# A change to a kernel

A Trainium2 kernel in raw Bass. Each change is traced through the code before it is run; then its result is given, and at the end why.

## The inputs

From the reference program:

~~~python
D_MODEL = 2048
BATCH = 1
SEQ = 256
DEPTH = 1
ATT_HEAD_DIM = 128
ATT_HEADS_PER_GROUP = 8
DILATION_GROUPS = ((128, 1), (512, 4), (2048, 16))
N_ATT_GROUPS = len(DILATION_GROUPS)
ATT_GROUP_WIDTH = ATT_HEADS_PER_GROUP * ATT_HEAD_DIM
ROPE_DIM = ATT_HEAD_DIM // 4
ROPE_THETA = 500000.0
ATT_BLOCK = 128
RET_HEADS = 8
RET_QK_DIM = D_MODEL // 16
RET_V_DIM = 2 * RET_QK_DIM
RET_CHUNK = 128
RET_ROT_BASE = 10000.0
N_EXPERT_GROUPS = 4
EXPERTS_PER_GROUP = 8
N_EXPERTS = N_EXPERT_GROUPS * EXPERTS_PER_GROUP
TOP_K = 2
EXPERT_HIDDEN = D_MODEL // 4
MOE_BLOCK = 128
ALPHA = (2.0 * DEPTH) ** 0.25
BETA = (8.0 * DEPTH) ** -0.25
LN_EPS = 1e-5
NEG_INF = -1e30
IN_SPLITS = (N_ATT_GROUPS * ATT_GROUP_WIDTH,) * 3 + (RET_HEADS * RET_QK_DIM,) * 2 + (RET_HEADS * RET_V_DIM,) * 2 + (D_MODEL,) * 2
IN_WIDTH = sum(IN_SPLITS)
kernel_name = "hybrid_dilated_attn_retention_hmoe_deepnorm"
_drawn_inputs = setup_inputs
def setup_inputs(seed: int = 0) -> dict:
    key = jax.random.key(seed)
    ks = jax.random.split(key, 17)
    f32 = jnp.float32
    L, D = DEPTH, D_MODEL
    nrm = lambda k, shape, scale: jax.random.normal(k, shape, f32) * scale
    return {
        "x": nrm(ks[0], (BATCH, SEQ, D), 1.0),
        "positions": jnp.broadcast_to(jnp.arange(SEQ, dtype=jnp.int32), (BATCH, SEQ)),
        "w_in": nrm(ks[1], (L, D, IN_WIDTH), D ** -0.5),
        "w_branch_attn": nrm(ks[2], (L, ATT_GROUP_WIDTH, D), ATT_GROUP_WIDTH ** -0.5),
        "w_branch_ret": nrm(ks[3], (L, RET_HEADS * RET_V_DIM, D), (RET_HEADS * RET_V_DIM) ** -0.5),
        "w_out": nrm(ks[4], (L, D, D), BETA * D ** -0.5),
        "ln1_scale": 1.0 + nrm(ks[5], (L, D), 0.02),
        "ln1_bias": nrm(ks[6], (L, D), 0.02),
        "w_group_router": nrm(ks[7], (L, D, N_EXPERT_GROUPS), D ** -0.5),
        "b_group_router": nrm(ks[8], (L, N_EXPERT_GROUPS), 0.01),
        "w_expert_router": nrm(ks[9], (L, N_EXPERT_GROUPS, D, EXPERTS_PER_GROUP), D ** -0.5),
        "b_expert_router": nrm(ks[10], (L, N_EXPERT_GROUPS, EXPERTS_PER_GROUP), 0.01),
        "w_expert_gate": nrm(ks[11], (L, N_EXPERTS, D, EXPERT_HIDDEN), D ** -0.5),
        "w_expert_up": nrm(ks[12], (L, N_EXPERTS, D, EXPERT_HIDDEN), D ** -0.5),
        "w_expert_down": nrm(ks[13], (L, N_EXPERTS, EXPERT_HIDDEN, D), BETA * EXPERT_HIDDEN ** -0.5),
        "ln2_scale": 1.0 + nrm(ks[14], (L, D), 0.02),
        "ln2_bias": nrm(ks[15], (L, D), 0.02),
    }
def setup_inputs(seed=0):
    import zlib
    import numpy as np
    out = dict(_drawn_inputs(seed))
    spreads = {}
    factors = {'b_group_router': 18.636, 'b_expert_router': 8.0, 'ln2_scale': 7.768, 'ln2_bias': 7.664}
    for name, (base, spread) in spreads.items():
        noise = np.random.default_rng([zlib.crc32(name.encode()), seed]).standard_normal(out[name].shape)
        drawn = base * np.exp(spread * noise) if base else spread * noise
        out[name] = __import__('jax').numpy.asarray(drawn.astype(out[name].dtype))
    for name, factor in factors.items():
        out[name] = (out[name] * factor).astype(out[name].dtype)
    return out
~~~

## The kernel

This version passes the check below. Parts that the changes do not touch are left out, as marked.

~~~python
import math
from contextlib import ExitStack
import numpy as np
import concourse.bass as bass
from concourse import mybir
F32 = mybir.dt.float32
F32R = mybir.dt.float32r
I32 = mybir.dt.int32
ALU = mybir.AluOpType
ACT = mybir.ActivationFunctionType
AX_X = mybir.AxisListType.X
P = 128
SEQ = 256
TOK = SEQ // P
D = 2048
KD = D // P
CH = 512
# ... lines 18 to 27 left out
NE, NGRP, EPG = 32, 4, 8
HID = 512
KH = HID // P
ROWS = 64
ASSIGN = SEQ * 2
MORE = ASSIGN // ROWS
# ... lines 34 to 65 left out
READ = {c: TPC * c + TPC - 1 + LAG for c in range(NC)}
# ... lines 67 to 89 left out
KQ = 8
UNITS = 6
GU = 4
KB2 = KH // (UNITS - GU)
QS = KD // KQ
WR_LOADS = QS * (1 + NGRP) + 4
# ... lines 96 to 109 left out
C_END = C_MASK + KEYS
# ... lines 111 to 118 left out
def constants():
    t = np.arange(P)
    first = np.zeros((P, C_END), np.float32)
    col = C_MASK
    for tile in range(TOK):
        q = tile * P + t[:, None]
        k = np.arange((tile + 1) * P)[None, :]
        for window, dilation in GROUPS:
            ok = (k <= q) & (q - k <= window) & ((q - k) % dilation == 0)
            first[:, col:col + k.size] = np.where(ok, 0.0, NEG)
            col += k.size
    first[:, C_ID:C_ID + P] = np.eye(P)
    first[:, C_TRI:C_TRI + P] = t[:, None] <= t[None, :]
    inv_a = 500000.0 ** (-np.arange(0, 2 * ROT_A, 2) / (2 * ROT_A))
    inv_r = 10000.0 ** (-np.linspace(0.0, 1.0, ROT_R))
    first[:, C_INV:C_INV + NI] = np.concatenate([inv_a, inv_r])
    gamma = 1.0 - 2.0 ** (-5.0 - np.arange(HEADS))
    n = (np.arange(TOK)[None, :] * P + t[:, None]).astype(np.float64)
    for half in range(2):
        for tile in range(TOK):
            for h in range(HH):
                at = (half * TOK + tile) * HH + h
                g = gamma[half * HH + h]
                first[:, C_QS + at] = g ** n[:, tile]
                first[:, C_KS + at] = g ** -n[:, tile] * DH ** -0.5
# ... lines 144 to 149 left out
    route[:, R_ROW] = t % ROWS
    route[:, R_ID:R_ID + P] = np.eye(P)
    return first, route
def build(nc, x, positions, w_in, w_branch_attn, w_branch_ret, w_out, ln1_scale, ln1_bias,
# ... lines 154 to 213 left out
    Z = at("Z", 180, [TOK, D])
    XC = at("XC", 176, [TOK, CH])
    W = at("W", 80, [UNITS, 8 * CH])
# ... lines 217 to 219 left out
    XT = at("XT", 0, [KD, ASSIGN + ROWS])
# ... lines 221 to 269 left out
    ITAB = small("ITAB", [2 * MORE + 1 + NE], I32)
    XE = at("XE", 36, [KD, ROWS])
# ... lines 272 to 274 left out
    HT = at("HT", 46, [KH, ROWS])
    YH = at("YH", 48, [2 * CH], F32R)
    YL = at("YL", 72, [2 * CH], F32R)
# ... lines 278 to 283 left out
    HITW = at("HITW", 70, [2, SEQ])
    GS = at("GS", 76, [SEQ], F32R)
    YPR = at("YPR", 176, [2 * SEQ])
    WTR = at("WTR", 178, [2 * SEQ])
    BS2 = at("BS2", 78, [TOK, 4, 6])
    MV2 = at("MV2", 78.5, [TOK, 2])
# ... lines 290 to 292 left out
    WROW = at("WROW", 78.9, [1])
    PS = ctx.enter_context(nc.psum_tensor("PS", [P, 8, CH], F32))
# ... lines 295 to 297 left out
    def sem(name):
        return ctx.enter_context(nc.semaphore(name))
    raw_landed = [sem(f"raw_landed{i}") for i in range(RING)]
    hi_done, lo_done, tile_used = sem("hi_done"), sem("lo_done"), sem("tile_used")
    sums_read = sem("sums_read")
    x_landed = [sem(f"x_landed{q}") for q in range(4)]
    pos_landed, c_landed, m_landed = sem("pos_landed"), sem("c_landed"), sem("m_landed")
    x_turned, x_high, x_low, red_done, trig_done = (sem("x_turned"), sem("x_high"), sem("x_low"),
                                                    sem("red_done"), sem("trig_done"))
    nat_ready, rotated, g_used = sem("nat_ready"), sem("rotated"), sem("g_used")
    turned, turn_read = sem("turned"), sem("turn_read")
    scored, masked, exped = sem("scored"), sem("masked"), sem("exped")
    p_turned, pt_act, pt_dve, o_done, o_norm = (sem("p_turned"), sem("pt_act"), sem("pt_dve"),
                                                sem("o_done"), sem("o_norm"))
    r_scored, r_masked, r_done, r_stats, r_rstd, r_norm, r_turned, r_read = (
        sem("r_scored"), sem("r_masked"), sem("r_done"), sem("r_stats"), sem("r_rstd"),
        sem("r_norm"), sem("r_turned"), sem("r_read"))
    b_high, b_low, m_ready, m_turned, m_read = (sem("b_high"), sem("b_low"), sem("m_ready"),
                                                sem("m_turned"), sem("m_read"))
    y_read, xc_landed, z_done = sem("y_read"), sem("xc_landed"), sem("z_done")
    m_high, m_low = sem("m_high"), sem("m_low")
    rc_landed, wr_landed, ln_stats, ln_rstd, nmr_ready, zn_dve, zn_act = (
        sem("rc_landed"), sem("wr_landed"), sem("ln_stats"), sem("ln_rstd"), sem("nmr_ready"),
        sem("zn_dve"), sem("zn_act"))
    z_high, z_low, z_turned, x1_act, x1_dve, logits, lt_read, lt_turned = (
        sem("z_high"), sem("z_low"), sem("z_turned"), sem("x1_act"), sem("x1_dve"), sem("logits"),
        sem("lt_read"), sem("lt_turned"))
    placed, counts_read, diag_ready, row_sums, row_read = (sem("placed"), sem("counts_read"),
                                                           sem("diag_ready"), sem("row_sums"),
                                                           sem("row_read"))
    g_max, g_exp, v_diff, v_exp, assigned, counted, val_ready, row_done, table_ready = (
        sem("g_max"), sem("g_exp"), sem("v_diff"), sem("v_exp"), sem("assigned"), sem("counted"),
# ... lines 330 to 337 stand in the diff
    s1_landed, s2_landed, scaled, c_stats, c_rstd, rows_done, stored = (
        sem("s1_landed"), sem("s2_landed"), sem("scaled"), sem("c_stats"), sem("c_rstd"),
        sem("rows_done"), sem("stored"))
    x_rows = x.rearrange("b (t p) d -> p (b t) d", p=P)
    out_rows = out.rearrange("b (t p) d -> p (b t) d", p=P)
    w_in_k = w_in.rearrange("l (k p) n -> p (l k) n", p=P)
    w_a_k = w_branch_attn.rearrange("l (k p) n -> p (l k) n", p=P)
    w_r_k = w_branch_ret.rearrange("l (k p) n -> p (l k) n", p=P)
    w_o_k = w_out.rearrange("l (k p) n -> p (l k) n", p=P)
    gate_w = w_expert_gate.rearrange("l e (j p k) h -> p (l e) j (k h)", p=P, k=KQ)
    up_w = w_expert_up.rearrange("l e (j p k) h -> p (l e) j (k h)", p=P, k=KQ)
    down_w = w_expert_down.rearrange("l e (p u b) d -> p (l e) u (b d)", u=UNITS - GU, b=KB2)
    def channels(row, k):
        return row.rearrange("p (j c k) -> p j k c", j=QS, k=KQ)[:, k // KQ, k % KQ]
    def turn_index(kind, a, t=0):
        return next(n for n, (_, kd, b, u) in enumerate(TURNS) if (kd, b, u) == (kind, a, t))
    def load_tile(eng, tile, i, src):
        eng.wait_ge(lo_done, tile + 1)
        eng.dma_start(RAW[:, i % RING], src).then_inc(raw_landed[i % RING], 16)
    def split_high(act, tile, i, turn):
        act.wait_ge(raw_landed[i % RING], (turn + i // RING) * 16 + 16)
        act.wait_ge(tile_used, tile + 1)
        act.activation(WH[:, i % RING], RAW[:, i % RING], ACT.Copy).then_inc(hi_done, 1)
    def split_low(dve, tile, i):
        dve.wait_ge(hi_done, tile + 1)
        dve.tensor_tensor(WL[:, i % RING], RAW[:, i % RING], WH[:, i % RING].bitcast(F32),
                          ALU.subtract).then_inc(lo_done, 1)
    def multiply_tile(pe, tile, i, high, low, k0, bank, first, last):
        pe.wait_ge(lo_done, tile + RING + 1)
        for j in range(KT):
            for t in range(TOK):
                hs, ls = (s[:, k0 + j, t * P:(t + 1) * P] for s in (high, low))
                wh, wl = WH[:, i % RING, j], WL[:, i % RING, j]
                end = last and j == KT - 1
                pe.matmul(PS[:, bank + t], hs, wh, start=first and j == 0, stop=False)
                pe.matmul(PS[:, bank + t], hs, wl, start=False, stop=False)
                mm = pe.matmul(PS[:, bank + t], ls, wh, start=False, stop=end)
        mm.then_inc(tile_used, 1)
        return mm
    block = ctx.enter_context(nc.Block())
    @block.sync
    def _(sp):
        def load_x(q):
            sp.dma_start(XN[:, :, q * CH:(q + 1) * CH], x_rows[:, :, q * CH:(q + 1) * CH]).then_inc(x_landed[q], 16)
        sp.sem_inc(lo_done, RING)
        sp.dma_start(CST[:, 0:C_FIRST], consts[:, 0:C_FIRST]).then_inc(c_landed, 16)
        for half in range(2):
            for c, (_, _, col, step) in enumerate(CHUNKS):
                for i in range(TPC):
                    load_tile(sp, half * TILES + c * TPC + i, i,
                              w_in_k[:, KT * i:KT * i + KT, half * step + col:half * step + col + CH])
                    if half == 0 and c == 0:
                        if i < 4:
                            load_x(i)
                        if i == 3:
                            sp.dma_start(POSI[:], positions.rearrange("b (t p) -> p (b t)", p=P),
                                         allow_slow_non_contiguous=True).then_inc(pos_landed, 16)
# ... lines 395 to 410 stand in the diff
            load_tile(sp, T2 + n, n, (w_a_k if a else w_r_k)[:, KT * i:KT * i + KT, j * CH:(j + 1) * CH])
            if n in EARLY:
                if EARLY[n] == 0:
                    sp.wait_ge(y_read, 4)
                else:
                    sp.wait_ge(tile_used, T2 + RING)
                load_slot(0, 0, EARLY[n])
        for n in range(OUT):
            j, i = divmod(n, TPC)
            load_tile(sp, T3 + n, n, w_o_k[:, KT * i:KT * i + KT, j * CH:(j + 1) * CH])
            if n == 12:
                sp.wait_ge(m_low, KD)
                sp.dma_start(XC[:], x_rows[:, :, 0:CH]).then_inc(xc_landed, 16)
            if i == TPC - 2 and j:
                sp.wait_ge(z_done, j)
                sp.dma_start(XC[:], x_rows[:, :, j * CH:(j + 1) * CH]).then_inc(xc_landed, 16)
            if n == 11:
                sp.wait_ge(y_read, 8)
                sp.wait_ge(m_turned, 8)
                sp.dma_start(RC[:], route_consts).then_inc(rc_landed, 16)
                for j in range(QS):
                    ks = slice(KQ * j, KQ * j + KQ)
                    sp.dma_start(WR[:, ks, 0:NGRP],
                                 w_group_router.rearrange("l (j p k) g -> p (l j) k g", p=P, k=KQ)[:, j],
                                 allow_slow_non_contiguous=True).then_inc(wr_landed, 16)
                    for g in range(NGRP):
                        sp.dma_start(WR[:, ks, NGRP + EPG * g:NGRP + EPG * g + EPG],
                                     w_expert_router[:, g].rearrange("l (j p k) e -> p (l j) k e", p=P, k=KQ)[:, j],
                                     allow_slow_non_contiguous=True).then_inc(wr_landed, 16)
                for m, v in enumerate((ln1_scale, ln1_bias)):
                    sp.dma_start(LSB[:, m].rearrange("p (j k) -> p j k", k=KQ),
                                 v.rearrange("l (j p k) -> p (l j) k", p=P, k=KQ),
                                 allow_slow_non_contiguous=True).then_inc(wr_landed, 16)
                sp.dma_start(BR_B[:, 0:NGRP], b_group_router.broadcast_to((P, NGRP))).then_inc(wr_landed, 16)
                sp.dma_start(BR_B[:, NGRP:NGRP + NE], b_expert_router.rearrange("l g e -> l (g e)")
                             .broadcast_to((P, NE))).then_inc(wr_landed, 16)
            if n in LATE:
                if n == 10:
                    sp.wait_ge(y_read, 8)
                load_slot(0, 0, LATE[n])
# ... lines 451 to 458 stand in the diff
        sp.wait_ge(table_ready, 1)
        n_more = sp.value_load(ITAB[0:1, 2 * MORE:2 * MORE + 1], min_val=0, max_val=MORE)
        with sp.If(n_more > 0):
# ... lines 462 to 468 stand in the diff
            sp.dma_start(out_rows[:, t, c0:c0 + 2 * CH], Z[:, t, c0:c0 + 2 * CH]).then_inc(stored, 16)
        sp.wait_ge(stored, 16 * 2 * TOK)
# ... lines 471 to 477 stand in the diff
                pe.wait_ge(x_landed[b // 2], 16)
            if b >= X_BANKS:
                pe.wait_ge(x_low, b - X_BANKS + 1)
            for k in (2 * b, 2 * b + 1):
                for t in range(TOK):
                    c0 = (k % 2) * SEQ + t * P
                    mm = pe.transpose(PS[:, 2 + b % X_BANKS, c0:c0 + P], XN[:, t, k * P:(k + 1) * P], ident)
            mm.then_inc(x_turned, 1)
        turn_x(0)
        turn_x(1)
        def chunk_read(half, c):
            if c in NATS:
                pe.wait_ge(nat_ready, half * len(NATS) + NATS.index(c) + 1)
            else:
                pe.wait_ge(sums_read, half * NP + PLAIN.index(c) + 2)
        def att_scores(half, h):
            pe.wait_ge(turn_read, half * NT + turn_index("chunk", 2 * NG - 1, 1) + 2)
            if h:
                pe.wait_ge(o_norm, half * HH + h)
            for t in range(TOK):
                n = (t + 1) * P
                for g in range(NG):
                    dst = PS[:, S0, g * P:g * P + n] if t == 0 else (
                        PS[:, S1:S2 + 1].rearrange("p b n -> p (b n)")[:, g * n:(g + 1) * n])
                    mm = pe.matmul(dst, QT[:, g, h, t * P:(t + 1) * P], KTT[:, g, h, 0:n],
                                   start=True, stop=True)
            mm.then_inc(scored, 1)
        def att_turn(half, h):
# ... lines 506 to 641 left out
        for b in range(8):
            pe.wait_ge(zn_dve, 2 * (b // 4) + 2)
            pe.wait_ge(zn_act, 2 * (b // 4) + 2)
            for k in (2 * b, 2 * b + 1):
                for t in range(TOK):
                    c0 = (k % 2) * SEQ + t * P
                    mm = pe.transpose(PS[:, b, c0:c0 + P], channels(Z[:, t], k), rid)
# ... lines 649 to 658 left out
                               RC[p0:p0 + NR, R_ID + p0:R_ID + p0 + NR], start=True, stop=True)
        mm.then_inc(lt_turned, 1)
        pe.wait_ge(assigned, 1)
        pe.matmul(PS[:, 1, PL:PL + 2 * NE], upper, AC[:].rearrange("p t e -> p (t e)"), start=True, stop=False)
        pe.matmul(PS[:, 1, PL + NE:PL + 2 * NE], ones, AC[:, 0], start=False, stop=False)
        pe.matmul(PS[:, 1, PL:PL + 2 * NE], ones, CUM[:].rearrange("p t e -> p (t e)"), start=False,
                  stop=True).then_inc(placed, 1)
        pe.matmul(PS[:, 7, PST:PST + NE], ones, CUM[:, 0], start=True, stop=True)
        pe.matmul(PS[:, 7, PNS:PNS + NE], ones, AC[:, 0], start=True, stop=False)
        pe.matmul(PS[:, 7, PNS:PNS + NE], ones, AC[:, 1], start=False, stop=True).then_inc(counted, 1)
        def sort_rows(k):
            bank = 2 + k % 6
            if k >= 6:
                pe.wait_ge(xt_stored, k - 5)
            elif bank == 7:
                pe.wait_ge(counts_read, 1)
            for t in range(TOK):
                if k == 0:
                    pe.wait_ge(sel_ready, t + 1)
                    pe.wait_ge(z_low, t + 1)
                for part in (ZH, ZL):
                    mm = pe.matmul(PS[:, bank], channels(part[:, t], k), SEL[:, t],
                                   start=t == 0 and part is ZH, stop=t == 1 and part is ZL)
            mm.then_inc(xt_sums, 1)
        def gate_up(item, q, rows):
            for m in range(2):
                pe.wait_ge(w_landed[2 * q + m], item * 16 + 16)
            for j in range(KQ):
                k = KQ * q + j
# ... lines 688 to 695 stand in the diff
                mm = pe.transpose(PS[:, 1, b * ROWS:(b + 1) * ROWS],
# ... lines 697 to 704 stand in the diff
                    for m in range(2):
                        col = (b % KB2) * D + (2 * m + n) * CH
                        mm = pe.matmul(PS[m * ROWS:(m + 1) * ROWS, 2 + n], HT[:, b],
# ... lines 708 to 727 stand in the diff
                sort_rows(2 * c + 1)
            if c in (4, 8):
                pe.wait_ge(xt_stored, 2 * c)
                gate_up(0, c // 4 - 1, XT)
            if c in (5, 6):
                pe.wait_ge(diag_ready, 1)
                if c == 6:
                    pe.wait_ge(row_read, 1)
                pe.matmul(PS[:, 1], ones, DIAG[:, c - 5].rearrange("p a n -> p (a n)"), start=True,
                          stop=True).then_inc(row_sums, 1)
            if c == 7:
                pe.wait_ge(row_read, 2)
                pe.wait_ge(val_ready, 1)
                pe.matmul(PS[0:1, 1, 0:MORE], VAL[:, 0:1], rid[:, 0:MORE], start=True, stop=True)
# ... lines 742 to 762 stand in the diff
        act.sem_inc(sums_read, 1)
        act.sem_inc(turn_read, 1)
        def high_x(b):
            act.wait_ge(x_turned, b + 1)
            act.activation(XH[:, 2 * b:2 * b + 2].rearrange("p k n -> p (k n)"), PS[:, 2 + b % X_BANKS],
                           ACT.Copy).then_inc(x_high, 1)
        def read_chunk(half, c):
            kind, g, _, _ = CHUNKS[c]
            act.wait_ge(tile_used, half * TILES + TPC * (c + 1) + RING)
            src = PS[:, pair(half, c):pair(half, c) + 2]
            if c in NATS:
                before = [d for d in NATS if d < c]
                if before and before[-1] in ROTS:
                    act.wait_ge(turned, half * NT + turn_index("chunk", before[-1], 1) + 1)
                elif before:
                    act.wait_ge(g_used, half * len(GRS) + GRS.index(before[-1]) + 1)
                if kind == "gr":
                    act.activation(TH[:], src, ACT.Tanh, scale=0.5)
                act.activation(NAT[:], src, ACT.Copy).then_inc(nat_ready, 1)
            elif kind == "va":
                act.activation(VA[:, g], src, ACT.Copy).then_inc(sums_read, 1)
            elif kind == "vr":
                act.activation(VR[:, g], src, ACT.Copy).then_inc(sums_read, 1)
            else:
                dst = GT[:, half:half + 1, g // 2, :, (g % 2) * CH:(g % 2 + 1) * CH]
                act.activation(dst.rearrange("p o t n -> p (o t) n"), src, ACT.Tanh,
                               scale=0.5).then_inc(sums_read, 1)
        def read_turn(half, n, kind, a, t):
            act.wait_ge(turned, half * NT + n + 1)
# ... lines 792 to 875 left out
            if n in M_PAIRS:
                merged_high(M_PAIRS[n])
        act.wait_ge(nmr_ready, 1)
        for j in range(4):
            cols = slice(j * CH, (j + 1) * CH)
            act.activation(Z[:, 1, cols], Z[:, 1, cols], ACT.Identity, bias=NMR[:, 1:2],
                           scale=RSTD1[:, 1:2]).then_inc(zn_act, 1)
        act.wait_ge(wr_landed, 16 * WR_LOADS)
        for b in range(0, 8, 2):
            act.wait_ge(z_turned, b + 1)
            for k in (2 * b, 2 * b + 1):
                mm = act.activation(X1T[:, k], PS[:, b, (k % 2) * SEQ:(k % 2 + 1) * SEQ], ACT.Identity,
                                    bias=LSB[:, 1, k:k + 1], scale=LSB[:, 0, k:k + 1])
            mm.then_inc(x1_act, 1)
        act.wait_ge(zn_dve, 4)
        act.wait_ge(zn_act, 4)
        for t in range(TOK):
            act.activation(ZH[:, t], Z[:, t], ACT.Copy).then_inc(z_high, 1)
        act.wait_ge(logits, 1)
        for p0 in (0, 64):
            act.activation(LTS[p0:p0 + NGRP + NE], PS[p0:p0 + NGRP + NE, 0, 0:SEQ], ACT.Copy).then_inc(lt_read, 1)
        act.wait_ge(g_max, 1)
        act.activation(G4[:], G4[:], ACT.Exp).then_inc(g_exp, 1)
        act.wait_ge(v_diff, 1)
        act.activation(V2[:], V2[:], ACT.Exp).then_inc(v_exp, 1)
        for k in range(KD):
            act.wait_ge(xt_sums, k + 1)
            if k == 6:
# ... lines 904 to 927 stand in the diff
            if part == 0:
                dve.wait_ge(c_landed, 16)
                dve.wait_ge(pos_landed, 16)
                dve.tensor_copy(POSF[:], POSI[:])
                dve.memset(HALFN[:], -0.5)
                dve.drain()
                for t in range(TOK):
                    dve.tensor_scalar(ANG[:, t], CST[:, C_INV:C_INV + NI], POSF[:, t:t + 1], None, ALU.mult)
                dve.drain()
                for f, quarter in ((0, 0.25), (1, 0.0)):
                    dve.tensor_scalar(TURN[:, f], ANG[:], 1.0 / (2 * math.pi), quarter, ALU.mult, ALU.add)
            c1 = 6.28125
            c2 = float(np.float32(math.floor((2 * math.pi - c1) * 2 ** 21) / 2 ** 21))
            c3 = 2 * math.pi - c1 - c2
            if part == 1:
                whole = 1.5 * 2.0 ** 23
                dve.tensor_scalar(TURN[:], TURN[:], whole, whole, ALU.add, ALU.subtract)
                dve.drain()
                for f in range(2):
                    dve.scalar_tensor_tensor(RED[:, f], TURN[:, f], -c1, ANG[:], ALU.mult, ALU.add)
                dve.drain()
                dve.scalar_tensor_tensor(RED[:], TURN[:], -c2, RED[:], ALU.mult, ALU.add)
            if part == 2:
                dve.scalar_tensor_tensor(RED[:], TURN[:], -c3, RED[:], ALU.mult, ALU.add)
                dve.drain()
                dve.tensor_scalar(RED[:, 0], RED[:, 0], math.pi / 2, None, ALU.add)
                dve.drain()
                dve.tensor_scalar(RED[:], RED[:], 3.1415925, -3.1415925, ALU.min, ALU.max).then_inc(red_done, 1)
# ... lines 956 to 1026 left out
        def ret_norm(half, h):
            dve.wait_ge(r_done, half * HH + h + 1)
            for t in range(TOK):
                dve.bn_stats(BST[:, t], PS[:, S1, t * RV:(t + 1) * RV])
            dve.drain()
            for t in range(TOK):
                last = dve.bn_aggr(MV[:, t], BST[:, t])
# ... lines 1034 to 1104 left out
        def residual(j):
# ... lines 1106 to 1109 left out
            dve.scalar_tensor_tensor(Z[:, :, j * CH:(j + 1) * CH], XC[:], ALPHA,
                                     PS[:, out_pair(j):out_pair(j) + 2], ALU.mult, ALU.add).then_inc(z_done, 1)
            dve.drain()
            for t in range(TOK):
                dve.bn_stats(BS1[:, t, j], Z[:, t, j * CH:(j + 1) * CH])
# ... lines 1115 to 1130 left out
        for t in range(TOK):
            last = dve.bn_aggr(MV1[:, t], BS1[:, t].rearrange("p j s -> p (j s)"))
# ... lines 1133 to 1135 left out
        for j in range(4):
            cols = slice(j * CH, (j + 1) * CH)
            dve.tensor_scalar(Z[:, 0, cols], Z[:, 0, cols], MV1[:, 0, 0:1], RSTD1[:, 0:1], ALU.subtract,
# ... lines 1139 to 1147 left out
        def low_half(t):
            dve.wait_ge(z_high, t + 1)
            dve.tensor_tensor(ZL[:, t], Z[:, t], ZH[:, t].bitcast(F32), ALU.subtract).then_inc(z_low, 1)
# ... lines 1151 to 1156 left out
        def first_max(vals, n, top, index, tmp):
            dve.tensor_reduce(top, vals, AX_X, ALU.max)
# ... lines 1159 to 1163 left out
            dve.tensor_reduce(index, tmp, AX_X, ALU.min)
# ... lines 1165 to 1199 left out
        def pick(dst, src):
# ... lines 1201 to 1203 left out
            dve.tensor_reduce(dst[:].rearrange("p n t -> p (n t)"),
                              PICK[:].rearrange("p n t e -> p (n t) e"), AX_X, ALU.add)
# ... lines 1206 to 1218 left out
        for t in range(TOK):
            dve.scalar_tensor_tensor(Z[:, t], Z[:, t], ALPHA, S1B[:], ALU.mult, ALU.mult)
        dve.drain()
        for t in range(TOK):
            last = dve.scalar_tensor_tensor(Z[:, t], B1B[:], ALPHA, Z[:, t], ALU.mult, ALU.add)
# ... lines 1224 to 1226 left out
        dve.tensor_reduce(GSUM[:], G4[:], AX_X, ALU.add)
# ... lines 1228 to 1252 left out
        dve.tensor_scalar(NOV[:], NS[:], float(ROWS), None, ALU.is_gt)
        dve.drain()
        for b in range(2, SEQ // ROWS):
            dve.scalar_tensor_tensor(NOV[:], NS[:], float(b * ROWS), NOV[:], ALU.is_gt, ALU.add)
# ... lines 1257 to 1259 left out
        dve.tensor_scalar(BLK[:], RANK[:], float(ROWS), None, ALU.is_ge)
# ... lines 1261 to 1268 left out
        dve.scalar_tensor_tensor(BLK[:], BLK[:], float(ROWS), RANK[:], ALU.mult, ALU.add)
# ... lines 1270 to 1272 left out
        for f, v in enumerate((YPOS, WT)):
            for n in range(2):
                for t in range(TOK):
                    last = dve.tensor_scalar(DIAG[:, f, TOK * n + t], ident, v[:, n, t:t + 1], None, ALU.mult)
        last.then_inc(diag_ready, 1)
        pidx = RC[:, R_P:R_P + 1]
        dve.tensor_scalar(PA[:], OVS[:], pidx, None, ALU.is_le)
        dve.tensor_scalar(PB[:], OVE[:], pidx, None, ALU.is_gt)
        dve.drain()
        dve.tensor_tensor(PA[:], PA[:], PB[:], ALU.mult)
        dve.drain()
        dve.tensor_tensor(PB[:], PA[:], RC[:, R_E:R_E + NE], ALU.mult)
        dve.drain()
        dve.tensor_reduce(VAL[:, 0:1], PB[:], AX_X, ALU.add)
        dve.drain()
        dve.tensor_scalar(PB[:], OVS[:], pidx, -1.0, ALU.subtract, ALU.add)
        dve.drain()
        dve.scalar_tensor_tensor(PB[:], PB[:], -float(ROWS), START[:], ALU.mult, ALU.add)
        dve.drain()
        dve.tensor_tensor(PB[:], PB[:], PA[:], ALU.mult)
        dve.drain()
        dve.tensor_reduce(VAL[:, 1:2], PB[:], AX_X, ALU.add)
        dve.tensor_reduce(VAL[:, 2:3], NOV[:], AX_X, ALU.add).then_inc(val_ready, 1)
        dve.memset(XT[:, :, ASSIGN:ASSIGN + ROWS], 0.0).then_inc(pad_done, 1)
        for f, rows in enumerate((YPR, WTR)):
            dve.wait_ge(row_sums, f + 1)
            dve.tensor_copy(rows[:], PS[:, 1]).then_inc(row_read, 1)
        dve.wait_ge(row_done, 1)
        dve.tensor_copy(ITAB[0:1, 0:2 * MORE + 1], PS[0:1, 1, 0:2 * MORE + 1])
# ... lines 1302 to 1315 stand in the diff
            dve.tensor_scalar(HIT[:].rearrange("p n t -> p (n t)"), YPR[:], PBASE[:, 0:1], None, ALU.is_equal)
            dve.drain()
# ... lines 1318 to 1353 stand in the diff
                cols = slice(h * 2 * CH, (h + 1) * 2 * CH)
                dve.scalar_tensor_tensor(Z[:, t, cols], Z[:, t, cols], MV2[:, t, 0:1], S2B[:, cols],
                                         ALU.subtract, ALU.mult)
            dve.drain()
            if t == 0:
                dve.wait_ge(c_rstd, 2)
            for h in range(2):
                cols = slice(h * 2 * CH, (h + 1) * 2 * CH)
                dve.scalar_tensor_tensor(Z[:, t, cols], Z[:, t, cols], RSTD2[:, t:t + 1], B2B[:, cols],
                                         ALU.mult, ALU.add).then_inc(rows_done, 1)
    @block.gpsimd
    def _(pool):
        pool.memset(EPS[:], LN_EPS)
        pool.drain()
        def rstd(var, tmp, dst, half_neg, wait, value, done):
            pool.wait_ge(wait, value)
            pool.tensor_tensor(tmp, var, EPS[:, 0:tmp.shape[1]], ALU.add)
            pool.drain()
            pool.tensor_tensor(dst, tmp, half_neg, ALU.pow).then_inc(done, 1)
        for half in range(2):
            for h in range(HH):
                rstd(MV[:, :, 1], VE[:], RSTD[:], HALFN[:], r_stats, half * HH + h + 1, r_rstd)
        rstd(MV1[:, :, 1], VE1[:], RSTD1[:], NHF[:], ln_stats, 1, ln_rstd)
        def take(item, row):
            pool.tensor_copy(XE[:], XT[:, :, bass.ds(row, ROWS)]).then_inc(xe_ready, 1)
        pool.wait_ge(table_ready, 1)
        pool.wait_ge(pad_done, 1)
        pool.wait_ge(xt_stored, KD)
# ... lines 1382 to 1396 stand in the diff
_INS = ["x", "positions", "w_in", "w_branch_attn", "w_branch_ret", "w_out", "ln1_scale", "ln1_bias",
        "w_group_router", "b_group_router", "w_expert_router", "b_expert_router", "w_expert_gate",
        "w_expert_up", "w_expert_down", "ln2_scale", "ln2_bias"]
def kernel(**inputs):
    import numpy as _np
    import concourse.bacc as _bacc
    from concourse import mybir as _mybir
    from concourse.bass_utils import run_bass_kernel_spmd as _run
    nc = _bacc.Bacc("TRN2", target_bir_lowering=False, num_devices=1)
    arrays, args = {}, []
    first, route = constants()
    both = [(n, _np.ascontiguousarray(inputs[n])) for n in _INS] + [("first", first), ("route", route)]
    for name, a in both:
        arrays[f"in_{name}_dram"] = a
        args.append(nc.dram_tensor(f"in_{name}_dram", a.shape, _mybir.dt.from_np(a.dtype), kind="ExternalInput").ap())
    args.append(nc.dram_tensor("out_dram", (1, SEQ, D), _mybir.dt.float32, kind="ExternalOutput").ap())
    build(nc, *args)
    r = _run(nc, [arrays], core_ids=[0])
    return r.results[0]["out_dram"]
~~~

## The check

Each version is built for the chip and then run in the instruction-level simulator with its race detector on. The run must end, and the outputs must be finite and agree with the reference within bounds. A version can fail by a data race, a semaphore race, a deadlock, NaN or inf, wrong values, a read of memory that it has not written, or a refusal by the build. The simulator fills memory that was never written with NaN and refuses most reads of bytes that still belong to an earlier tile.

## Change 1, to the kernel above

~~~diff
--- before.py
+++ after.py
@@ -330,8 +330,9 @@
         sem("val_ready"), sem("row_done"), sem("table_ready"))
     sel_ready, xt_sums, xt_stored, pad_done = sem("sel_ready"), sem("xt_sums"), sem("xt_stored"), sem("pad_done")
     w_landed = [sem(f"w_landed{c}") for c in range(UNITS)]
-    w_used, xe_ready, tanh_done, h_ready, h_turned, ht_ready = (
-        sem("w_used"), sem("xe_ready"), sem("tanh_done"), sem("h_ready"),
+    gu_used, d_used, w_ready = sem("gu_used"), sem("d_used"), sem("w_ready")
+    xe_ready, tanh_done, h_ready, h_turned, ht_ready = (
+        sem("xe_ready"), sem("tanh_done"), sem("h_ready"),
         sem("h_turned"), sem("ht_ready"))
     y_act, y_dve, g_ready, spread, added = (sem("y_act"), sem("y_dve"), sem("g_ready"),
                                             sem("spread"), sem("added"))
@@ -395,16 +396,20 @@
                         if i == 5:
                             sp.dma_start(CST[:, C_FIRST:C_END], consts[:, C_FIRST:C_END]).then_inc(m_landed, 16)
         def load_slot(item, expert, c):
-            sp.wait_ge(w_used, item * UNITS + c + 1)
             if c < GU:
+                sp.wait_ge(gu_used, item * GU + c + 1)
                 src = (gate_w, up_w)[c % 2]
                 sp.dma_start(W[:, c], src[:, bass.ds(expert, 1), c // 2, :]
                              .rearrange("p e n -> p (e n)")).then_inc(w_landed[c], 16)
             else:
+                sp.wait_ge(d_used, item * (UNITS - GU) + c - GU + 1)
                 sp.dma_start(W[:, c], down_w[:, bass.ds(expert, 1), c - GU, :]
                              .rearrange("p e d -> p (e d)")).then_inc(w_landed[c], 16)
-        def load_expert(item, expert):
-            for c in range(UNITS):
+        def load_gate_up(item, expert):
+            for c in range(GU):
+                load_slot(item, expert, c)
+        def load_down(item, expert):
+            for c in range(GU, UNITS):
                 load_slot(item, expert, c)
         for n in range(BR):
             j, a, i = branch_tile(n)
@@ -451,8 +456,11 @@
         sp.wait_ge(tile_used, T4 + RING)
         sp.dma_start(S1B[:], ln1_scale.broadcast_to((P, D))).then_inc(s1_landed, 16)
         sp.dma_start(B1B[:], ln1_bias.broadcast_to((P, D))).then_inc(s1_landed, 16)
-        with sp.Fori(1, NE) as e:
-            load_expert(e, e)
+        load_gate_up(1, 1)
+        with sp.Fori(0, NE - 2) as i:
+            load_gate_up(i + 2, i + 2)
+            load_down(i + 1, i + 1)
+        load_down(NE - 1, NE - 1)
         sp.wait_ge(xt_sums, KD)
         sp.dma_start(S2B[:], ln2_scale.broadcast_to((P, D))).then_inc(s2_landed, 16)
         sp.dma_start(B2B[:], ln2_bias.broadcast_to((P, D))).then_inc(s2_landed, 16)
@@ -462,7 +470,8 @@
             with sp.Fori(0, MORE) as i:
                 with sp.If(i < n_more):
                     expert = sp.value_load(ITAB[0:1, bass.ds(i, 1)], min_val=0, max_val=NE - 1)
-                    load_expert(i + NE, expert)
+                    load_gate_up(i + NE, expert)
+                    load_down(i + NE, expert)
         for n in range(2 * TOK):
             sp.wait_ge(rows_done, n + 1)
             t, c0 = n // 2, (n % 2) * 2 * CH
@@ -471,7 +480,8 @@
     @block.tensor
     def _(pe):
         ident = CST[:, C_ID:C_ID + P]
-        pe.sem_inc(w_used, UNITS)
+        pe.sem_inc(gu_used, GU)
+        pe.sem_inc(d_used, UNITS - GU)
         pe.wait_ge(c_landed, 16)
         def turn_x(b):
             if b % 2 == 0:
@@ -688,8 +698,8 @@
                 for m in range(2):
                     mm = pe.matmul(PS[m * ROWS:(m + 1) * ROWS, 0], rows[:, k, 0:ROWS],
                                    W[:, 2 * q + m, j * HID:(j + 1) * HID], start=k == 0, stop=k == KD - 1)
-            mm.then_inc(w_used, 2)
-        def after_gate_up(item):
+            mm.then_inc(gu_used, 2)
+        def turn_hidden(item):
             pe.wait_ge(table_ready, 1)
             pe.wait_ge(h_ready, item + 1)
             for b in range(KH):
@@ -697,8 +707,12 @@
                                   HB[0:ROWS].rearrange("p (c b) -> p b c", b=KH)[:, b],
                                   RC[0:ROWS, R_ID:R_ID + ROWS])
             mm.then_inc(h_turned, 1)
-            pe.wait_ge(ht_ready, item + 1)
-            for b in range(KH):
+        def down(item, blocks, first=False):
+            for b in blocks:
+                if b == 0:
+                    pe.wait_ge(ht_ready, item + 1)
+                    if not first:
+                        pe.wait_ge(y_dve, item * 2)
                 if b % KB2 == 0:
                     pe.wait_ge(w_landed[GU + b // KB2], item * 16 + 16)
                 for n in range(2):
@@ -708,20 +722,20 @@
                                        W[:, GU + b // KB2, col:col + CH], start=b == 0,
                                        stop=b == KH - 1)
                 if b % KB2 == KB2 - 1:
-                    mm.then_inc(w_used, 1)
-        def spread_rows(item):
-            pe.wait_ge(g_ready, item + 1)
-            for t in range(TOK):
-                for n in range(2):
-                    pe.wait_ge(added, item * 4 + (2 * t + n + 1))
-                    for part, y, ready in ((0, YH, y_act), (1, YL, y_dve)):
-                        if t == 0:
-                            pe.wait_ge(ready, item * 2 + (n + 1))
-                        for m in range(2):
-                            mm = pe.matmul(PS[:, 4 + 2 * n + m], GS[m * ROWS:(m + 1) * ROWS, t * P:(t + 1) * P],
-                                           y[m * ROWS:(m + 1) * ROWS, n * CH:(n + 1) * CH],
-                                           start=part == 0, stop=part == 1)
-                    mm.then_inc(spread, 1)
+                    mm.then_inc(d_used, 1)
+        def spread_rows(item, t):
+            if t == 0:
+                pe.wait_ge(g_ready, item + 1)
+            for n in range(2):
+                pe.wait_ge(added, item * 4 + (2 * t + n + 1))
+                for part, y, ready in ((0, YH, y_act), (1, YL, y_dve)):
+                    if t == 0:
+                        pe.wait_ge(ready, item * 2 + (n + 1))
+                    for m in range(2):
+                        mm = pe.matmul(PS[:, 4 + 2 * n + m], GS[m * ROWS:(m + 1) * ROWS, t * P:(t + 1) * P],
+                                       y[m * ROWS:(m + 1) * ROWS, n * CH:(n + 1) * CH],
+                                       start=part == 0, stop=part == 1)
+                mm.then_inc(spread, 1)
         for c in range(9):
             if c < 8:
                 sort_rows(2 * c)
@@ -742,21 +756,38 @@
                 pe.matmul(PS[0:1, 1, MORE:2 * MORE], VAL[:, 1:2], rid[:, 0:MORE], start=True, stop=True)
                 pe.matmul(PS[0:1, 1, 2 * MORE:2 * MORE + 1], VAL[:, 2:3], rid[:, 0:1], start=True,
                           stop=True).then_inc(row_done, 1)
-        after_gate_up(0)
-        def expert(item):
-            pe.wait_ge(xe_ready, item + 1)
-            for q in range(QS):
-                gate_up(item, q, XE)
-            spread_rows(item - 1)
-            after_gate_up(item)
-        with pe.Fori(1, NE) as e:
-            expert(e)
+        turn_hidden(0)
+        pe.wait_ge(xe_ready, 2)
+        gate_up(1, 0, XE)
+        gate_up(1, 1, XE)
+        down(0, range(KH), first=True)
+        with pe.Fori(0, NE - 2) as i:
+            turn_hidden(i + 1)
+            pe.wait_ge(xe_ready, i + 3)
+            gate_up(i + 2, 0, XE)
+            spread_rows(i, 0)
+            gate_up(i + 2, 1, XE)
+            spread_rows(i, 1)
+            down(i + 1, range(KH))
+        turn_hidden(NE - 1)
+        down(NE - 1, (0, 1))
+        spread_rows(NE - 2, 0)
+        down(NE - 1, (2,))
+        spread_rows(NE - 2, 1)
+        down(NE - 1, (3,))
+        for t in range(TOK):
+            spread_rows(NE - 1, t)
         n_more = pe.value_load(ITAB[0:1, 2 * MORE:2 * MORE + 1], min_val=0, max_val=MORE)
         with pe.If(n_more > 0):
             with pe.Fori(0, MORE) as i:
                 with pe.If(i < n_more):
-                    expert(i + NE)
-        spread_rows(n_more + (NE - 1))
+                    pe.wait_ge(xe_ready, i + (NE + 1))
+                    for q in range(QS):
+                        gate_up(i + NE, q, XE)
+                    turn_hidden(i + NE)
+                    down(i + NE, range(KH))
+                    for t in range(TOK):
+                        spread_rows(i + NE, t)
     @block.scalar
     def _(act):
         act.sem_inc(tile_used, RING)
@@ -904,24 +935,33 @@
                 act.wait_ge(scaled, 1)
             act.activation(XT[:, k, 0:ASSIGN], PS[:, 2 + k % 6], ACT.Identity, bias=LSB[:, 1, k:k + 1],
                            scale=LSB[:, 0, k:k + 1]).then_inc(xt_stored, 1)
-        def expert(item):
-            act.wait_ge(w_used, item * UNITS + UNITS + GU)
+        def hidden_tanh(item):
+            act.wait_ge(gu_used, item * GU + 2 * GU)
             act.activation(TG[0:ROWS], PS[0:ROWS, 0], ACT.Tanh, scale=0.5).then_inc(tanh_done, 1)
+        def hidden_copy(item):
             act.wait_ge(h_turned, item + 1)
             act.activation(HT[:].rearrange("p b n -> p (b n)"), PS[:, 1, 0:KH * ROWS],
                            ACT.Copy).then_inc(ht_ready, 1)
-            act.wait_ge(w_used, item * UNITS + 2 * UNITS)
-            act.wait_ge(g_ready, item + 1)
+        def y_high(item):
+            act.wait_ge(d_used, (item + 2) * (UNITS - GU))
+            act.wait_ge(w_ready, item + 1)
             for n in range(2):
                 act.activation(YH[:, n * CH:(n + 1) * CH], PS[:, 2 + n], ACT.Copy,
                                scale=WROW[:, 0:1]).then_inc(y_act, 1)
-        with act.Fori(0, NE) as e:
-            expert(e)
+        hidden_tanh(0)
+        with act.Fori(0, NE - 1) as i:
+            hidden_copy(i)
+            hidden_tanh(i + 1)
+            y_high(i)
+        hidden_copy(NE - 1)
+        y_high(NE - 1)
         n_more = act.value_load(ITAB[0:1, 2 * MORE:2 * MORE + 1], min_val=0, max_val=MORE)
         with act.If(n_more > 0):
             with act.Fori(0, MORE) as i:
                 with act.If(i < n_more):
-                    expert(i + NE)
+                    hidden_tanh(i + NE)
+                    hidden_copy(i + NE)
+                    y_high(i + NE)
     @block.vector
     def _(dve):
         def angles(part):
@@ -1302,14 +1342,13 @@
         dve.tensor_copy(ITAB[0:1, 2 * MORE + 1:2 * MORE + 1 + NE], START[0:1]).then_inc(table_ready, 1)
         dve.wait_ge(xt_sums, KD)
         dve.tensor_scalar(PBASE[:], RC[:, R_ROW:R_ROW + 1], float(-ROWS), None, ALU.add)
-        def expert(item, first=False):
+        def hidden(item):
             dve.wait_ge(tanh_done, item + 1)
             dve.scalar_tensor_tensor(SG[0:ROWS], TG[0:ROWS], 1.0, PS[0:ROWS, 0], ALU.add, ALU.mult)
             dve.drain()
             dve.scalar_tensor_tensor(HB[0:ROWS], SG[0:ROWS], 0.5, PS[ROWS:2 * ROWS, 0], ALU.mult,
                                      ALU.mult).then_inc(h_ready, 1)
-            if not first:
-                add_rows(item - 1)
+        def row_weights(item):
             dve.drain()
             dve.tensor_scalar(PBASE[:], PBASE[:], float(ROWS), None, ALU.add)
             dve.drain()
@@ -1318,36 +1357,60 @@
             dve.tensor_tensor(HITW[:].rearrange("p n t -> p (n t)"), HIT[:].rearrange("p n t -> p (n t)"),
                               WTR[:], ALU.mult)
             dve.drain()
-            dve.tensor_reduce(WROW[:], HITW[:].rearrange("p n t -> p (n t)"), AX_X, ALU.add)
+            dve.tensor_reduce(WROW[:], HITW[:].rearrange("p n t -> p (n t)"), AX_X, ALU.add).then_inc(w_ready, 1)
+        def row_tokens(item):
             dve.drain()
             dve.tensor_tensor(GS[:], HIT[:, 0], HIT[:, 1], ALU.add).then_inc(g_ready, 1)
+        def y_low(item):
             for n in range(2):
                 dve.wait_ge(y_act, item * 2 + (n + 1))
                 dve.scalar_tensor_tensor(YL[:, n * CH:(n + 1) * CH], PS[:, 2 + n], WROW[:, 0:1],
                                          YH[:, n * CH:(n + 1) * CH].bitcast(F32), ALU.mult,
                                          ALU.subtract).then_inc(y_dve, 1)
-        def add_rows(item, tiles=range(TOK)):
-            for t in tiles:
-                for n in range(2):
-                    dve.wait_ge(spread, item * 4 + (2 * t + n + 1))
-                    z = Z[:, t].rearrange("p (m n c) -> p n m c", m=2, n=2)[:, n]
-                    dve.tensor_tensor(z, PS[:, 4 + 2 * n:6 + 2 * n], z, ALU.add).then_inc(added, 1)
+        def add_rows(item, t):
+            for n in range(2):
+                dve.wait_ge(spread, item * 4 + (2 * t + n + 1))
+                z = Z[:, t].rearrange("p (m n c) -> p n m c", m=2, n=2)[:, n]
+                dve.tensor_tensor(z, PS[:, 4 + 2 * n:6 + 2 * n], z, ALU.add).then_inc(added, 1)
+        def row_stats(t):
+            dve.drain()
+            for j in range(4):
+                dve.bn_stats(BS2[:, t, j], Z[:, t, j * CH:(j + 1) * CH])
+            dve.drain()
+            dve.bn_aggr(MV2[:, t], BS2[:, t].rearrange("p j s -> p (j s)")).then_inc(c_stats, 1)
         dve.sem_inc(added, 2)
-        expert(0, first=True)
-        with dve.Fori(1, NE) as e:
-            expert(e)
+        hidden(0)
+        hidden(1)
+        row_weights(0)
+        row_tokens(0)
+        with dve.Fori(0, NE - 2) as i:
+            y_low(i)
+            add_rows(i, 0)
+            hidden(i + 2)
+            row_weights(i + 1)
+            add_rows(i, 1)
+            row_tokens(i + 1)
+        y_low(NE - 2)
+        add_rows(NE - 2, 0)
+        row_weights(NE - 1)
+        add_rows(NE - 2, 1)
+        row_tokens(NE - 1)
+        y_low(NE - 1)
+        for t in range(TOK):
+            add_rows(NE - 1, t)
+            row_stats(t)
         n_more = dve.value_load(ITAB[0:1, 2 * MORE:2 * MORE + 1], min_val=0, max_val=MORE)
         with dve.If(n_more > 0):
             with dve.Fori(0, MORE) as i:
                 with dve.If(i < n_more):
-                    expert(i + NE)
-        for t in range(TOK):
-            add_rows(n_more + (NE - 1), [t])
-            dve.drain()
-            for j in range(4):
-                dve.bn_stats(BS2[:, t, j], Z[:, t, j * CH:(j + 1) * CH])
-            dve.drain()
-            dve.bn_aggr(MV2[:, t], BS2[:, t].rearrange("p j s -> p (j s)")).then_inc(c_stats, 1)
+                    hidden(i + NE)
+                    row_weights(i + NE)
+                    row_tokens(i + NE)
+                    y_low(i + NE)
+                    for t in range(TOK):
+                        add_rows(i + NE, t)
+            for t in range(TOK):
+                row_stats(t)
         dve.wait_ge(s2_landed, 32)
         for t in range(TOK):
             for h in range(2):
@@ -1382,15 +1445,16 @@
         pool.sem_inc(xe_ready, 1)
         with pool.Fori(1, NE) as e:
             row = pool.value_load(ITAB[0:1, bass.ds(e + (2 * MORE + 1), 1)], min_val=0, max_val=ASSIGN)
-            pool.wait_ge(w_used, e * UNITS + GU)
+            pool.wait_ge(gu_used, e * GU + GU)
             take(e, row)
         n_more = pool.value_load(ITAB[0:1, 2 * MORE:2 * MORE + 1], min_val=0, max_val=MORE)
         with pool.If(n_more > 0):
             with pool.Fori(0, MORE) as i:
                 with pool.If(i < n_more):
                     row = pool.value_load(ITAB[0:1, bass.ds(i + MORE, 1)], min_val=0, max_val=ASSIGN)
-                    pool.wait_ge(w_used, i * UNITS + NE * UNITS + GU)
+                    pool.wait_ge(gu_used, i * GU + (NE + 1) * GU)
                     take(i + NE, row)
+            pool.wait_ge(c_stats, 2 * TOK)
         for t in range(TOK):
             rstd(MV2[:, t:t + 1, 1], VE2[:, t:t + 1], RSTD2[:, t:t + 1], NHF[:, t:t + 1], c_stats, t + 1, c_rstd)
     ctx.close()
~~~

### Trace

1. Hunks in order.
 - Semaphores: `w_used` is split into `gu_used` and `d_used`; `w_ready` is new.
 - SP: `load_slot` waits on the split counts; `load_gate_up` and `load_down` are skewed by one item; the MORE branch calls both.
 - PE: two initial `sem_inc`s; `after_gate_up` becomes `turn_hidden` (bank 1) and `down` (banks 2, 3, with a new `y_dve` wait); `spread_rows` (banks 4 to 7) goes per tile; the item loop is re-pipelined.
 - ACT: `expert` is split into `hidden_tanh` (TG), `hidden_copy` (HT) and `y_high` (YH), and skewed.
 - DVE: `expert` is split into `hidden`, `row_weights`, `row_tokens`, `y_low`; `add_rows` goes per tile; `row_stats` comes before the MORE branch and again inside it.
 - Pool: waits move to `gu_used`; a `c_stats` wait of 4 is added in the MORE branch.

2. Weight counts, with UNITS 6, GU 4, KH 4, KB2 2, QS 2. `pe.sem_inc(gu_used, GU)` gives 4 and each `gate_up(item, q)` adds 2. Item 1 slot 0 waits for 5, met at 6 after q=0; slot 2 waits for 7, met at 8 after q=1. For item 31, slot 3 waits 128, which is 4 + 31·4, all of item 30. `d_used` starts at 2 and rises at b=1 and b=3. Item 1 slot 4 waits 3 and slot 5 waits 4; item 31 slot 5 waits 64 = 2 + 31·2. Every slot overwrite follows its last reader. The item 0 loads wait at most 4 and 2, which the initial increments meet.

3. Can SP and PE block each other? SP trip i loads gate/up i+2 (needs PE gate_up i+1) and then down i+1 (needs PE down i). PE finishes both before its own trip i: ahead of the loop it does gate_up(1) and down(0), and trip i ends with `down(i + 1, range(KH))`. Item 0's down weights come from the earlier `load_slot(0, 0, ...)` calls. The last trip i=29 loads gate/up 31 and down 30, and `load_down(NE - 1, NE - 1)` finishes. Each item is loaded once.

4. Coverage. PE turns hidden 0, 1..30, 31; gates 1, 2..31; downs 0, 1..30, 31; spreads 0..29, 30, 31. ACT does tanh 0, 1..31, copies 0..30, 31, and y_high likewise. DVE does hidden 0, 1, 2..31; row_weights 0, 1..30, 31; y_low 0..29, 30, 31. None is missed or doubled.

5. First trip by hand.
 - `hidden_tanh(0)` waits gu_used 8 = 4 + 4. DVE hidden(0) raises h_ready to 1 and PE transposes.
 - gate_up(1) waits xe_ready 2, which is the pool's initial 1 plus take(1); take(1) waits gu_used 8.
 - ACT copies HT, and tanh(1) waits 12, met before `down(0, ...)`. DVE hidden(1), row_weights(0) and row_tokens(0) follow.
 - y_high(0) waits d_used 4 and w_ready 1; y_low(0) gives y_dve 2.
 - PE turn_hidden(1) has h_ready 2. spread(0,0) needs `added` 1 and 2, met by `dve.sem_inc(added, 2)`. gate_up(2,1) follows. spread(0,1) needs `added` 3 and 4 from add_rows(0,0), which needs only spread 1 and 2.
 - DVE hidden(2) needs tanh_done 3, so gu_used 16, raised before spread(0,1). No cycle.

6. Middle trip i=15. DVE y_low(15) needs d_used 34 = 2 + 16·2, raised by PE's previous trip. down(16) waits y_dve 32, which y_low(15) completes, and ht_ready 17, from hidden_copy(16) after y_high(15). This closes.

7. Tail. turn_hidden(31) waits h_ready 32, from DVE trip 29, whose tanh(31) needs 132 = 4 + 128. `down(NE - 1, (0, 1))` waits ht_ready 32 and y_dve 62; y_high(30) needs d_used 64 and w_ready 31, all earlier. spread(30,0) needs `added` 121 and 122 = 2 + 120. spread(30,1) needs 123 and 124, from add_rows(30,0). y_high(31) needs d_used 66, raised at b=3, and w_ready 32. spread(31,0) needs g_ready 32 from row_tokens(31). All are met.

8. PSUM. Bank 0: is gate_up(i+2) ahead of DVE's read for item i+1? `turn_hidden(i + 1)` waits `h_ready`, signalled by the second DVE read, and ACT's read precedes it through tanh_done. Bank 1: down(i) waited ht_ready, so ACT has read it before turn_hidden(i+1); item 0 waits table_ready for the earlier DVE copy. Banks 2 and 3: the new `pe.wait_ge(y_dve, item * 2)` covers both readers, as y_low waits y_act; for item 0 the `xt_stored` 16 wait at c=8 covers the sort banks. Banks 4 to 7: spread number s waits for add s-2, the last user of its pair.

9. Does the tail interleaving destroy down(31)'s partial sum? The Trainium skill's PSUM page says a `first_mm` clears only its own bank and quadrants. The spread matmuls start in banks 4 to 7, while down holds 2 and 3 and starts only at b=0. The sum survives.

10. SBUF reuse across engines.
 - TG: tanh(i+1) follows h_turned(i), hence h_ready(i). HB: hidden(i+1) waits the tanh that follows that same h_turned.
 - HT: hidden_copy(i+1) follows y_high(i)'s wait for the whole of down(i).
 - YH and YL: is spread(i) finished when y_high(i+1) writes? It waits down(i+1), issued after both spread tiles. The Trainium skill's TensorE page states that matmuls complete in program order. At item 31 the last down increment, at b=3, follows spread(30,1).
 - GS: row_tokens(i+1) follows add_rows(i,1), which waits the last spread of item i.
 - XE: take(e) waits 4e + 4, which is gate_up(e-1) complete.

11. WROW is now signalled before GS. Could row_weights(i+1) overwrite WROW while y_high(i) reads it? y_low(i) stands earlier on DVE and waits both y_act counts. Its own WROW read is closed by the leading `dve.drain()`. y_low reading WROW is safe because row_tokens begins with a drain.

12. DVE neighbours. hidden(1) directly after hidden(0) rewrites SG, but its tanh wait already implies HB complete. HIT is kept from row_weights(i+1) to row_tokens(i+1); only add_rows stands between. Successive `add_rows` calls on one Z tile have drains between them. `row_stats` drains before reading Z and before aggregating; the later MV2 use for t=1 has another drain.

13. The MORE branch. Item 32's take waits 132 = 33·4, and xe_ready 33 matches `i + (NE + 1)`. PE, ACT and DVE run each extra item serially with consistent counts. Repeated row_stats brings c_stats to 4; Pool's `pool.wait_ge(c_stats, 2 * TOK)` keeps it off MV2 until then. With n_more zero, counts 1 and 2 suffice.

14. Each new semaphore rises on one engine only: PE for the used counts, DVE for `w_ready`. The two extra names stay within the 256 on the core, of which some are reserved. No new operand kind appears. Buffers placed in lines left out (TG, SG, HB, HIT, PBASE, S2B) cannot be checked for overlap; S2B still loads after down(30), as the old wait on `w_used` required.

15. No fault was found. The riskiest new access is y_high(31) overwriting YH after the split down; it closes on `act.wait_ge(d_used, (item + 2) * (UNITS - GU))`, met only after spread(30,1). The forecast is a pass, with the left-out placements as the remaining doubt.

Verdict before the run: it passes the check (chance of passing: 90 in 100).

### Result

The version passed the check.

## Why change 1 passed

A near version failed with a data race:

~~~text
PsumBankConflict: PSUM bank conflict (core 0): PE WRITE(PS) and the earlier DVE READ(PS) both use PSUM bank 2, partitions 0-31, and nothing orders them: the earlier instruction is DVE instruction #1223 and engine PE is only synchronized with DVE instructions through #1219.
[cut]
~~~

From that version to this one:

~~~diff
--- before.py
+++ after.py
@@ -708,8 +708,10 @@
                                   RC[0:ROWS, R_ID:R_ID + ROWS])
             mm.then_inc(h_turned, 1)
-        def down(item, blocks):
+        def down(item, blocks, first=False):
             for b in blocks:
                 if b == 0:
                     pe.wait_ge(ht_ready, item + 1)
+                    if not first:
+                        pe.wait_ge(y_dve, item * 2)
                 if b % KB2 == 0:
                     pe.wait_ge(w_landed[GU + b // KB2], item * 16 + 16)
@@ -759,5 +761,5 @@
         gate_up(1, 0, XE)
         gate_up(1, 1, XE)
-        down(0, range(KH))
+        down(0, range(KH), first=True)
         with pe.Fori(0, NE - 2) as i:
             turn_hidden(i + 1)
~~~

The easiest place to break is PSUM bank 2 at the tail, where `down(NE - 1, (0, 1))` is issued before `spread_rows(NE - 2, 0)`. Item 30's sums in banks 2 and 3 have two readers: ACT in `y_high` and DVE in `y_low`. `ht_ready` 32 comes from `hidden_copy(NE - 1)`, which ACT issues after `y_high(30)`, so it covers only ACT's reads. `turn_hidden(NE - 1)` waits `h_ready` 32, which DVE signals in trip 29, before `y_low(NE - 2)`.

In the loop, `spread_rows(i, 0)` already waits `y_dve` 2i+2 before `down(i + 1, range(KH))`, the same value as the new wait. Only the tail depends on `pe.wait_ge(y_dve, item * 2)`: at item 31 it is 62, reached when `y_low(30)` has finished both halves.

The near version lacks that line. Its message names a PE write and an earlier DVE read on bank 2, with PE synchronized only through #1219 and the read at #1223. The pair is likely the first matmul of `down(NE - 1, (0, 1))` and the n=0 read in `y_low(NE - 2)`; the message does not name the calls. The deciding rule, that two engines must be ordered on a PSUM bank, is in the message and in the Trainium skill's PSUM page.

The trace in hindsight. The forecast was right. Step 8 decided it, quoting `pe.wait_ge(y_dve, item * 2)` as covering both readers of banks 2 and 3; step 7 gives the tail value 62 = 31·2. Neither step adds that inside the loop `spread_rows(i, 0)` already supplies the same count, so only the tail needs the line.



Step 14 left buffer placement open, since those lines are left out; the simulated run raised no such fault, and on a chip this is not run.

To carry over. When a software-pipelined loop gets a hand-written tail that reorders stages, check for each reused PSUM bank that every reading engine is waited for there; a wait inside a stage moved later no longer protects the write.
